# A change to a kernel

A Trainium2 kernel in raw Bass. Each change is traced through the code before it is run; then its result is given, and at the end why.

## The inputs

From the reference program:

~~~python
D_MODEL = 1024
BATCH = 1
SEQ = 512
DEPTH = 2
HEAD_DIM = 64
N_HEADS_MOBA = 8
N_HEADS_DIL = 8
N_HEADS_EVEN = N_HEADS_MOBA + N_HEADS_DIL
EVEN_WIDTH = N_HEADS_EVEN * HEAD_DIM
MOBA_BLOCK = 256
MOBA_TOPK = 3
MOBA_Q_CHUNK = 32
DIL_PAIRS = ((128, 1), (512, 4), (2048, 16))
N_HEADS_DIFF = 8
DIFF_HEAD_DIM = 64
DIFF_WIDTH = N_HEADS_DIFF * 2 * DIFF_HEAD_DIM
DIFF_Q_BLOCK = 128
DIFF_EPS = 1e-5
D_FF = 2816
CONV_WIDTH = 3
ROPE_THETA = 10000.0
NORM_EPS = 1e-6
N_EVEN = (DEPTH + 1) // 2
N_ODD = DEPTH // 2
f32 = jnp.float32
RET_HEADS = 4
RET_QK_DIM = 128
RET_V_DIM = 256
MLSTM_HEADS = 4
MLSTM_QK_DIM = 128
MLSTM_V_DIM = 256
CONV_WIDTH_2 = 4
CHUNK = 128
D_FF_2 = -(-8 * D_MODEL // (3 * 256)) * 256
ROPE_BASE = 10000.0
NORM_EPS_2 = 1e-5
DEEPNORM_ALPHA = (2 * DEPTH) ** 0.25
DEEPNORM_BETA = (8 * DEPTH) ** -0.25
RET_QK = RET_HEADS * RET_QK_DIM
RET_V = RET_HEADS * RET_V_DIM
ML_QK = MLSTM_HEADS * MLSTM_QK_DIM
ML_V = MLSTM_HEADS * MLSTM_V_DIM
def setup_inputs(seed=0):
    out = dict(first_inputs(seed))
    for name, value in second_inputs(seed + 1).items():
        if name != "x":
            out[name + "_2"] = value
    return out
def setup_inputs(seed=0):
    import zlib
    import numpy as np
    out = dict(_drawn_inputs(seed))
    spreads = {}
    factors = {'odd_lambda_q1': 3.726,
     'odd_lambda_k2': 8.0,
     'b_merge_2': 8.0,
     'conv_b_2': 8.0,
     'ret_norm_g_2': 36.179,
     'mlstm_norm_g_2': 34.876}
    for name, (base, spread) in spreads.items():
        noise = np.random.default_rng([zlib.crc32(name.encode()), seed]).standard_normal(out[name].shape)
        drawn = base * np.exp(spread * noise) if base else spread * noise
        out[name] = __import__('jax').numpy.asarray(drawn.astype(out[name].dtype))
    for name, factor in factors.items():
        out[name] = (out[name] * factor).astype(out[name].dtype)
    return out
~~~

## The kernel

This version passes the check below. Parts that the changes do not touch are left out, as marked.

~~~python
import math
from contextlib import ExitStack
import numpy as np
import concourse.bass as bass
from concourse import mybir
from concourse.alu_op_type import AluOpType as ALU
F32 = mybir.dt.float32
F32R = mybir.dt.float32r
BF16 = mybir.dt.bfloat16
ACT = mybir.ActivationFunctionType
AX_X = mybir.AxisListType.X
P = 128
S = 512
D = 1024
DT = D // P
TB = S // P
# ... lines 17 to 21 left out
DK, DV, NH2 = 128, 256, 4
DEPTH = 2
ALPHA = (2 * DEPTH) ** 0.25
LAMBDA_INIT = 0.8 - 0.6 * math.exp(-0.3 * 1)
TRI = [sum((TB - j) * P for j in range(b)) for b in range(TB)]
TRQ = [sum((j + 1) * P for j in range(b)) for b in range(TB)]
TRI_N = TB * (TB + 1) // 2 * P
# ... lines 29 to 48 left out
def weight_units():
# ... lines 50 to 54 left out
    def tm(name, layer, k, c0, c1):
# ... lines 56 to 73 left out
    for l in range(2):
        rq, rv, rg, mqk, mv, mo, ga, gb = 0, 1024, 2048, 3072, 4096, 5120, 6152, 7176
# ... lines 76 to 110 left out
K = 1024
# ... lines 112 to 123 left out
    def mark(self, flow, *keys, by=1):
        self.count[flow] = self.count.get(flow, 0) + by
        for key in keys:
            self.at[flow, key] = self.count[flow]
        return self.sem(flow), by
    def after(self, flow, key):
        value = self.at.get((flow, key), 0)
        assert value or not self.final, (flow, key)
        return self.sem(flow), value
class Counting:
    def matmul(self, *a, **k):
        return self
# ... lines 136 to 141 left out
    def wait_ge(self, sem, value):
        if value > self.passed.get(sem.name, 0):
            self.passed[sem.name] = value
            self.engine.wait_ge(sem, value)
class Memory:
    def __init__(self, nc, banks):
        self.banks = banks
        self.bank = [banks[:, b * S:(b + 1) * S] for b in range(8)]
        base = -(-nc.sbuf_base // 64) * 64
        h, big = base + 16 * K, base + 48 * K
# ... lines 152 to 158 left out
        self.w_lo = [at(f"w_lo{i}", [P, UNIT], F32R, ring + 4 * K * (RAW + HL + i)) for i in range(HL)]
        self.scr = [at(f"scratch{i}", [P, S], F32, big + 88 * K + 2 * K * i) for i in range(4)]
        small_at = [ring + 44 * K]
        def small(name, cols, dt=F32):
            t = at(name, [P, cols], dt, small_at[0])
            small_at[0] += -(-cols * (2 if dt == BF16 else 4) // 32) * 32
            assert small_at[0] <= nc.sbuf_usable_end
# ... lines 166 to 175 left out
        self.masks_f32 = at("masks_f32", [P, 6 * P], F32, big)
        self.ident_bf, self.causal_bf, self.causal_t_bf = self.masks[:, 0:P], self.masks[:, P:2 * P], self.masks[:, 2 * P:6 * P]
        self.q, self.k, self.v, self.o_hi, self.o_lo, self.prob, self.prob_t, self.rope = {}, {}, {}, {}, {}, {}, {}, {}
        for st in "ed":
            self.q[st] = at(f"q_{st}", [P, DT, S], F32, big)
            self.k[st] = at(f"k_{st}", [P, DT, S], F32, big + 16 * K)
            self.o_hi[st] = at(f"o_hi_{st}", [P, DT, S], F32R, big)
            self.o_lo[st] = at(f"o_lo_{st}", [P, DT, S], F32R, big + 16 * K)
            self.v[st] = at(f"v_{st}", [P, TB, D], F32, big + 32 * K)
            prob_at = [big + kb * K for kb in (48, 53, 58, 63, 78, 83)]
            self.prob[st] = [at(f"prob{i}_{st}", [P, TRI_N], F32, a) for i, a in enumerate(prob_at)]
            self.prob_t[st] = [at(f"probt{i}_{st}", [P, TRI_N], F32, big + (68 + 5 * i) * K) for i in range(2)]
            self.rope[st] = at(f"rope_{st}", [P, 2 * S], F32, big + 80 * K)
# ... lines 189 to 197 stand in the diff
        self.sm_hi = [two(f"sm_ret_hi{j}_", [P, TRI_N], F32R, (16 + 5 * j) * K) for j in range(2)]
# ... lines 199 to 214 stand in the diff
        self.z_lo = two("z_lo", [P, DT, S], F32R, 48 * K + 64)
        self.y_ret = two("y_ret", [P, DT, S], F32, 64 * K + 64)
        self.mix_hi = two("mix_hi", [P, DT, S], F32R, 0)
        self.mix_lo = two("mix_lo", [P, DT, S], F32R, 16 * K)
# ... lines 219 to 227 stand in the diff
        return (self.tally if st == "d" else self.scr[4 + g // (DT // 2)])[:, S - width:S]
    def sums(self, b):
        return self.bank[b][:, 0:TB * WIDE].rearrange("p (t c) -> p t c", c=WIDE)[:, :, 0]
    def col(self, m, what, i=0, n=1):
        return self.stats[:, 16 * (m % 8) + 4 * what + i:16 * (m % 8) + 4 * what + i + n]
f32 = lambda ap: ap.bitcast(F32)
# ... lines 234 to 236 left out
class Panels:
    def __init__(self, next_unit):
        self.next_unit, self.turn = next_unit, 0
    def fm(self, tiles, k_tiles, tile0=0, beside=None, within={}, hold_last=False, pairs={}):
# ... lines 241 to 266 left out
        for _ in beside:
            pass
    def tm(self, beside):
# ... lines 270 to 275 left out
        for _ in beside:
# ... lines 277 to 279 left out
class AttentionBanks:
    def __init__(self, st):
        self.st, self.beside_product, self.pairs, self.turns, self.all_scored = st, True, 0, 0, False
    def scores(self):
# ... lines 284 to 337 left out
def pe_program(e, fl, m):
    w = Once(e)
    mark, after, bank = fl.mark, fl.after, m.bank
# ... lines 341 to 352 left out
    def tile_by_tile(st, f0, banks, kt0, k_tiles, hi, lo, u, ready):
# ... lines 354 to 372 left out
        products(0, banks[0], slice(0, S)).then_inc(*mark("gemm", ("tile", st, f0)))
        for i, b in enumerate(half_banks):
            bank_is_free(b)
            done = products(1, b, HALVES[i])
            if not i:
                done.then_inc(*mark("gemm", ("half", st, f0 + 1)))
            freed[b] = ("x_new", (st, f0 + 1) if i else (st, f0 + 1, 0))
        done.then_inc(*mark("gemm", ("tile", st, f0 + 1), *[("unit", u) for u, _, _ in units]))
    def gemm_fm(st, tiles, k_tiles, hi, lo, ready, evacuated, tile0=0, beside=None, after_panel=None,
# ... lines 382 to 384 left out
        for panel in range(first, tiles // 2):
            banks = pairs.get(panel, (2 * (at["turn"] % 2), 2 * (at["turn"] % 2) + 1))
            at["turn"] += 1
            f0 = tile0 + 2 * panel
            kt = 0
            while kt < k_tiles:
# ... lines 391 to 414 left out
                mm.then_inc(*mark("gemm", ("unit", u), *[("tile", st, f0 + j) for j in range(2) if kt == k_tiles],
# ... lines 416 to 450 left out
    def gemm_two_panels(ready, panels):
        banks = []
        for _ in panels:
            banks.append([2 * (at["turn"] % 2), 2 * (at["turn"] % 2) + 1])
            at["turn"] += 1
        def products(p, u, k, kt, step):
            weight, a = ((m.w_hi, m.h_hi), (m.w_lo, m.h_hi), (m.w_hi, m.h_lo))[step]
            w.wait_ge(*after(ready[step // 2], (ready[2], kt)))
# ... lines 459 to 471 left out
        for p, (st, f0, evacuated) in enumerate(panels):
# ... lines 473 to 476 left out
            mm.then_inc(*mark("gemm", ("unit", u), ("tile", st, f0), ("tile", st, f0 + 1)))
# ... lines 478 to 503 left out
        for _ in beside:
            pass
    def gemm_tm_in_halves(st, hi, lo, ready, evacuated, beside):
        units = {}
        for group in range(4 * DT):
# ... lines 509 to 515 left out
            for step, (a, wt) in enumerate(((hi, wh), (lo, wh), (hi, wl))):
                for b in (0, 1):
# ... lines 518 to 522 left out
                    if kt == DT - 1 and step == 2:
                        mm.then_inc(*mark("gemm", ("tm", st, panel, t), *[("unit", u)] * (t == 3)))
# ... lines 525 to 529 left out
        for _ in beside:
# ... lines 531 to 534 left out
        for _ in range(n):
# ... lines 536 to 539 left out
        for tb in blocks:
# ... lines 541 to 544 left out
        for tb in blocks:
# ... lines 546 to 553 left out
        for tb in range(TB):
# ... lines 555 to 563 left out
    def attention(st):
# ... lines 565 to 567 left out
        def scores(g, i):
            b = banks.scores()
            width = (i + 1) * P
            for c in range(2):
                bank_is_free(b[c])
            w.wait_ge(*after("roped", (st + "q", g)))
            w.wait_ge(*after("roped", (st + "k", g)))
            for c in range(2):
                p0 = c * HD
                e.matmul(bank[b[c]][:, 0:width], q[p0:p0 + HD, g, i * P:(i + 1) * P], k[p0:p0 + HD, g, 0:width],
                         start=True, stop=True).then_inc(*mark("scores", (st, g, i, c)))
# ... lines 579 to 588 left out
        def values(g, kb, c):
            b, width = banks.values(g), P // results
# ... lines 591 to 610 left out
        def finish_heads(f0, f1):
            yield
            for f in range(f0, f1):
                yield
                b = banks.turn()
                w.wait_ge(*after("head_inv", f0))
# ... lines 617 to 655 left out
        for _ in finishing:
            pass
        for _ in output:
# ... lines 659 to 681 left out
    for layer, st in enumerate("ed"):
# ... lines 683 to 723 left out
    for layer in range(DEPTH):
        L = str(layer)
        st = "r" + L
        ready = ("h_hi", "h_lo", st)
        def products(kind, h, score_banks, prepare_banks):
            if kind == "m":
                b = prepare_banks[h % 2]
                w.wait_ge(*after("a_cols", L))
                bank_is_free(b)
                for tb in range(TB):
                    c = MAX_COLS + tb * NH2 + h
                    t = e.transpose(bank[b][:, tb * P:(tb + 1) * P], every_column(m.stats[:, c:c + 1]), m.ident[:, :])
                t.then_inc(*mark("row_spread", (L, h)))
# ... lines 737 to 754 stand in the diff
        def split_outputs(h):
            high, low = m.sm_hi[h % 2][layer], m.sm_lo[h % 2][layer]
            v_high, v_low = m.rv_hi[layer], m.rv_lo[layer]
            w.wait_ge(*after("v_hi", (L, 1, 3)))
            w.wait_ge(*after("v_lo", (L, 1, 3)))
            for tb in range(TB):
                b = 4 + tb
                bank_is_free(b)
                for sb in range(tb + 1):
                    block = slice(TRI[sb] + (tb - sb) * P, TRI[sb] + (tb - sb + 1) * P)
                    w.wait_ge(*after("sm_hi", (L, h, sb)))
                    w.wait_ge(*after("sm_lo", (L, h, sb)))
                    for step, (sm, v) in enumerate(((high, v_high), (high, v_low), (low, v_high))):
                        o = e.matmul(bank[b][:, 0:DV], sm[:, block], v[:, sb, h * DV:(h + 1) * DV],
                                     start=sb == 0 and step == 0, stop=sb == tb and step == 2)
                o.then_inc(*mark("outputs", ("r" + L, h, tb)))
                freed[b] = ("out_row", ("r" + L, h, tb))
        def outputs(h):
            low, v_high, v_low, cols = m.sm_ml_lo[h % 2][layer], m.mv_hi[layer], m.mv_lo[layer], DV + 2
# ... lines 774 to 840 left out
        for tb in range(TB):
            e.transpose(bank[6][:, tb * 4:tb * 4 + 4], m.row[2][layer][R, tb * P:(tb + 1) * P], m.ident[R, R])
        w.wait_ge(*after("row_max", L))
        for tb in range(TB):
            e.transpose(bank[6][:, 32 + tb * 4:36 + tb * 4], m.row[1][layer][R, tb * P:(tb + 1) * P], m.ident[R, R])
        w.wait_ge(*after("row_floor", L))
        for tb in range(TB):
# ... lines 848 to 852 left out
        def gated(kind, name):
            late = []
            def transposes():
                for f in late:
                    b = 4 + f % 4
                    bank_is_free(b)
                    w.wait_ge(*after("headnorm", (kind + L, NH2 * TB - 1)))
                    for i in range(TB):
                        turned = m.head_block(kind, layer, f // 2, i)[:, f % 2 * P:(f % 2 + 1) * P]
# ... lines 862 to 884 left out
def act_program(e, fl, m, params, x_in):
    w = Once(e)
    mark, after, bank, scr, stats = fl.mark, fl.after, m.bank, m.scr, m.stats
    at = {"unit": 0, "split": 0}
    def split_unit():
        u = at["split"]
        if u < N_UNITS:
# ... lines 892 to 895 left out
            e.activation(m.w_hi[u % HL][:, 0:n], m.raw[u % RAW][:, 0:n], ACT.Copy).then_inc(*mark("w_hi", u))
# ... lines 897 to 909 left out
    def root(st, eps, summed):
        w.wait_ge(*after("sumsq", summed))
        e.activation(stats[:, 208:212], bank[SUMSQ][:, 0:TB], ACT.Sqrt, bias=m.eps[:, eps:eps + 1],
                     scale=1.0 / D).then_inc(*mark("root", st))
    def copy_inverse(st):
        w.wait_ge(*after("spread", st))
        e.activation(m.r_bc[:, :], bank[SPREAD][:, :], ACT.Copy).then_inc(*mark("r_bc", st))
    def load_root_table():
        e.activation(stats[:, 248:249], m.ones[:, 0:1], ACT.Sqrt)
    def residual(gemm, st, k_tiles, gain):
        for tiles in walk.fm(DT, k_tiles, hold_last=not gain):
            if not gain and tiles[0][0] == DT - 2:
                load_root_table()
            if gain:
                for f, _ in tiles:
                    w.wait_ge(*after("x_new", (gemm, f)))
                    e.activation(m.h_hi[:, f, :], m.x[:, f, :], ACT.Copy, scale=m.p(gain, f)).then_inc(*mark("h_hi", (st, f)))
# ... lines 927 to 936 left out
    def attention(st):
        prob, prob_t, v = m.prob[st], m.prob_t[st], m.v[st]
        results = 2 if st == "e" else 1
        def exp(g, i):
            width = (i + 1) * P
# ... lines 942 to 947 left out
        def transpose(g, kb, c):
            b = banks.turn()
            if (kb + c) % 2 == 0:
                w.wait_ge(*after("transposed", (st, g, c, kb)))
                width = (TB - kb) * P
                e.activation(prob_t[(g * results + c) % len(prob_t)][:, TRI[kb]:TRI[kb] + width], bank[b][:, 0:width],
                             ACT.Copy).then_inc(*mark("probt_act", (st, g, c, kb)))
        def values(g):
            b = banks.values(g)
            w.wait_ge(*after("values", (st, g, results - 1)))
            if st == "e":
                e.activation(m.o_hi[st][:, g, :], bank[b][:, :], ACT.Copy).then_inc(*mark("o_hi", (st, g)))
                return
            e.activation(m.q[st][:, g, :], bank[b][:, :], ACT.Copy).then_inc(*mark("o_copy", g))
# ... lines 962 to 965 left out
        def finish_heads(f0, f1):
            yield
            for f in range(f0, f1):
# ... lines 969 to 971 left out
                e.activation(m.o_hi[st][:, f, :], scr[f % 2][:, :], ACT.Copy).then_inc(*mark("o_hi", (st, f)))
# ... lines 973 to 1001 left out
        for _ in walk.fm(DT, DT):
# ... lines 1003 to 1007 left out
        for panel, (_, t) in walk.tm_in_halves(under_values(steps, do)):
            w.wait_ge(*after("gemm", ("tm", st + "v", panel, t)))
# ... lines 1010 to 1014 left out
        for _ in finishing:
            pass
    def hidden(tag, tiles, made):
        for f, _ in tiles:
            w.wait_ge(*after(made, (tag, f)))
            e.activation(m.hid_hi[int(tag)][:, f, :], scr[2 + f % 2][:, :], ACT.Copy).then_inc(*mark("hid_hi", (tag, f)))
    def conv_ffn(tag, st):
# ... lines 1022 to 1024 left out
        def gates(tiles):
# ... lines 1026 to 1030 left out
            for f, _ in tiles:
                w.wait_ge(*after("first_tap", (tag, f)))
                e.activation(scr[f % 2][:, :], scr[f % 2][:, :], ACT.Silu).then_inc(*mark("gate_act", (tag, f)))
# ... lines 1034 to 1046 left out
    def ffn(tag, beside):
        for panel in range(FT // 2):
            next(beside, None)
            for tiles in walk.fm(2, DT, 2 * panel):
                for f, b in tiles:
# ... lines 1052 to 1054 left out
                    e.activation(scr[f % 2][:, :], bank[b][:, :], ACT.Silu).then_inc(*mark("gate_act", (tag, f)))
            for tiles in walk.fm(2, DT, 2 * panel):
                hidden(tag, tiles, "value_in")
    def layer_norm(st, gemm, k_tiles, shift, split):
        def centre():
            load_root_table()
            w.wait_ge(*after("x_sum", st))
            e.activation(m.r_bc[:, :], bank[SUM][:, :], ACT.Copy, scale=-2.0 / D).then_inc(*mark("centre", st))
# ... lines 1063 to 1068 left out
        for tiles in walk.fm(DT, k_tiles, within={2: centre, 3: squares_four_five}, hold_last=True):
# ... lines 1070 to 1082 left out
        e.activation(stats[:, 212:216], m.sums(SPREAD), ACT.Copy, scale=-1.0 / D).then_inc(*mark("mean", st))
        e.activation(stats[:, 216:220], m.sums(SPREAD), ACT.Square, scale=1.0 / D).then_inc(*mark("mean_sq", st))
# ... lines 1085 to 1099 left out
    def last_tiles(st, gain, shift):
        for b, row in ((0, m.r_bc), (1, scr[3])):
            w.wait_ge(*after("row_again", (st, b)))
            e.activation(row[:, :], bank[b][:, :], ACT.Copy).then_inc(*mark("row_copy", (st, b)))
        for f in LAST_ORDER:
            w.wait_ge(*after("x_normed" if f < ON_POOL else "scaled_pool", (st, f)))
            e.activation(m.x[:, f, :], m.x[:, f, :], ACT.Identity, bias=m.p(shift, f),
                         scale=1.0 if f < ON_POOL else m.p(gain, f)).then_inc(*mark("x_shifted", (st, f)))
    def mlstm_values_high(panel):
        for t in ML_VALUES_ORDER[panel]:
            w.wait_ge(*after("gemm", ("tm", "mv" + L, panel, t)))
            e.activation(m.mv_heads(layer, t, panel), bank[t][:, :].rearrange("p (h c) -> p h c", h=2),
# ... lines 1112 to 1118 stand in the diff
                         ACT.Copy).then_inc(*mark("sm_hi", ("m" + L, h, sb)))
    def values_high(panel):
        for t in range(TB):
            w.wait_ge(*after("gemm", ("tm", "rv" + L, panel, t)))
            e.activation(m.rv_hi[layer][:, t, panel * 512:(panel + 1) * 512], bank[t][:, :],
                         ACT.Copy).then_inc(*mark("v_hi", (L, panel, t)))
    def weights_high(h, blocks):
        for sb in blocks:
            c0, c1 = TRI[sb], TRI[sb] + (TB - sb) * P
            w.wait_ge(*after("weighted", ("r" + L, h, sb)))
            if h >= 2:
# ... lines 1130 to 1136 stand in the diff
            for first in (0, 2):
                weights_high(h, (first, first + 1))
                yield
# ... lines 1140 to 1151 stand in the diff
        if h:
            w.wait_ge(*after("weighted", ("m" + L, h - 1, TB - 1)))
        for sb in range(TB):
            bias = stats[:, 64 + sb * NH2 + h:65 + sb * NH2 + h]
            c0, width = sb * P, (TB - sb - 1) * P
            gate = e.activation(gates_t[:, TRI[sb]:TRI[sb] + P], m.r_bc[:, c0:c0 + P], ACT.Exp, bias=bias)
            if width:
                e.activation(gates_t[:, TRI[sb] + P:TRI[sb] + P + width], bank[b][:, c0 + P:S], ACT.Exp, bias=bias)
        gate.then_inc(*mark("gates", (L, h)))
    def early_gates():
# ... lines 1162 to 1174 stand in the diff
            for f in late:
                w.wait_ge(*after("z_m", (kind + L, f)))
                e.activation(m.z_hi[layer][:, f, :], scr[f % 2][:, :], ACT.Copy).then_inc(*mark("z_hi", (kind + L, f)))
            late.clear()
        for panel in range(DT // 2):
            for tiles in walk.fm(2, DT, 2 * panel):
# ... lines 1181 to 1191 left out
        for tiles in walk.fm(2, DT, 2 * panel):
# ... lines 1193 to 1208 left out
    for f in range(DT):
        w.wait_ge(*after(f"x_in{f}", 0))
        e.activation(m.h_hi[:, f, :], m.x[:, f, :], ACT.Copy, scale=m.p("even_norm", f)).then_inc(*mark("h_hi", ("e", f)))
# ... lines 1212 to 1219 left out
    for n, st in enumerate("ed"):
# ... lines 1221 to 1226 left out
    for f in range(DT):
        w.wait_ge(*after("x_normed", ("r0", f)))
        e.activation(m.h_hi[:, f, :], m.x[:, f, :], ACT.Copy).then_inc(*mark("h_hi", ("r0", f)))
    shifting = iter(())
    for layer in range(DEPTH):
        L = str(layer)
        for tiles in walk.fm(DT, DT):
            for f, b in tiles:
                w.wait_ge(*after("gemm", ("tile", "qk" + L, f)))
                if f >= 2:
# ... lines 1237 to 1242 stand in the diff
        for panel in walk.tm(early_weights()):
            values_high(panel)
        for h in range(NH2):
            if h == NH2 - 1:
                w.wait_ge(*after("gate_parts", (L, DT - 1)))
                e.activation(scr[4][:, :], bank[2][:, :], ACT.Copy).then_inc(*mark("gate_copy", L))
            outputs("r", h)
            if h + 2 < NH2:
                weights_high(h + 2, range(TB))
        w.wait_ge(*after("head_stats", ("r" + L, NH2 * TB - 1)))
        e.activation(stats[:, 32:48], stats[:, 0:32].rearrange("p (c two) -> p c two", two=2)[:, :, 1], ACT.Sqrt,
                     bias=m.eps[:, 1:2]).then_inc(*mark("head_root", "r" + L))
        R = slice(0, NH2)
        z, _, a_row, _ = [t[layer] for t in m.row]
# ... lines 1257 to 1265 left out
        for tiles in walk.fm(DT, DT):
            for f, b in tiles:
                w.wait_ge(*after("gemm", ("tile", "mqk" + L, f)))
                if f >= 2:
                    w.wait_ge(*after("mqk_tap0", (L, f - 2)))
                e.activation(scr[2 + f % 2][:, :], bank[b][:, :], ACT.Copy).then_inc(*mark("mqk_copy", (L, f)))
# ... lines 1272 to 1283 stand in the diff
        for panel in walk.tm(early_gates()):
            mlstm_values_high(panel)
        gates(2, 2)
        outputs("m", 0, (0, 1))
        mlstm_weights_high(2, (0,))
        outputs("m", 0, (2, 3))
        outputs("m", 1, (0, 1))
        gates(3, 3)
        mlstm_weights_high(2, (1, 2, 3))
        outputs("m", 1, (2, 3))
        mlstm_weights_high(3, range(TB))
# ... lines 1295 to 1298 left out
        gated("r", ACT.Silu)
# ... lines 1300 to 1304 left out
        for panel in range(DT // 2):
            merge_gates("m", panel)
            for tiles in walk.fm(2, DT, 2 * panel):
                for f, _ in tiles:
                    w.wait_ge(*after("mix_sum", (L, f)))
                    e.activation(m.mix_hi[layer][:, f, :], scr[2 + f % 2][:, :], ACT.Copy).then_inc(*mark("mix_hi", (L, f)))
        ffn(str(2 + layer), layer_norm("u" + L, "wo" + L, DT, "ln1_b" + L, True))
        shifting = layer_norm("r" + str(layer + 1), f"dn{2 + layer}", FT, "ln2_b" + L, layer < DEPTH - 1)
    last_tiles(f"r{DEPTH}", "ln2_g" + L, "ln2_b" + L)
def dve_program(e, fl, m):
    w = Once(e)
    mark, after, bank, scr, stats = fl.mark, fl.after, m.bank, m.scr, m.stats
    at = {"unit": 0, "split": 0}
    swapped = []
    def split_unit():
        u = at["split"]
        if u < N_UNITS:
            n = UNITS[u][3] * UNITS[u][5]
            w.wait_ge(*after("w_hi", u))
            e.tensor_tensor(m.w_lo[u % HL][:, 0:n], m.raw[u % RAW][:, 0:n], f32(m.w_hi[u % HL][:, 0:n]),
                            ALU.subtract).then_inc(*mark("w_lo", u))
# ... lines 1326 to 1341 left out
        for tiles in walk.fm(DT, k_tiles, hold_last=st == "r0"):
# ... lines 1343 to 1409 left out
        for tiles in walk.fm(DT, k_tiles, within={2: centre, 3: squares_four_five}, hold_last=True):
# ... lines 1411 to 1433 left out
    def low_part(st, f, gain):
        w.wait_ge(*after("h_hi", (st, f)))
        e.scalar_tensor_tensor(m.h_lo[:, f, :], m.x[:, f, :], m.p(gain, f), f32(m.h_hi[:, f, :]),
                               ALU.mult, ALU.subtract).then_inc(*mark("h_lo", (st, f)))
    def add_swapped():
        for key, f, dst, sin in swapped:
# ... lines 1440 to 1443 left out
            e.tensor_tensor(dst, dst, sw[:, :], ALU.add).then_inc(*mark("roped", (key, f)))
# ... lines 1445 to 1447 left out
        for f, _ in tiles:
# ... lines 1449 to 1452 left out
    def attention(st):
# ... lines 1454 to 1471 left out
        def scores(g, i):
            for c, b in enumerate(banks.scores()):
                n, width = 2 * g + c, (i + 1) * P
                w.wait_ge(*after("scores", (st, g, i, c)))
                w.wait_ge(*after("mask_rows_in", 2 if st == "d" else 1))
                if g == 2:
                    w.wait_ge(*after("roped", (st + "k", DT - 1)))
# ... lines 1479 to 1508 left out
        def transpose(g, kb, c):
            b = banks.turn()
            if (kb + c) % 2:
                w.wait_ge(*after("transposed", (st, g, c, kb)))
                width = (TB - kb) * P
                e.tensor_copy(prob_t[(g * results + c) % len(prob_t)][:, TRI[kb]:TRI[kb] + width],
                              bank[b][:, 0:width]).then_inc(*mark("probt_dve", (st, g, c, kb)))
        def values(g):
            w.wait_ge(*after("o_hi", (st, g)))
            e.tensor_tensor(m.o_lo[st][:, g, :], bank[banks.values(g)][:, :], f32(m.o_hi[st][:, g, :]),
                            ALU.subtract).then_inc(*mark("o_lo", (st, g)))
# ... lines 1520 to 1525 left out
        def finish_heads(f0, f1):
            def head_low(f):
                w.wait_ge(*after("o_hi", (st, f)))
                e.tensor_tensor(m.o_lo[st][:, f, :], scr[f % 2][:, :], f32(m.o_hi[st][:, f, :]),
                                ALU.subtract).then_inc(*mark("o_lo", (st, f)))
# ... lines 1531 to 1546 left out
        def lambdas():
# ... lines 1548 to 1555 left out
            e.tensor_tensor(stats[:, 204:205], stats[:, 203:204], stats[:, 202:203],
                            ALU.subtract).then_inc(*mark("lam_difference", 0))
# ... lines 1558 to 1596 left out
        for panel, (t, _) in walk.tm_in_halves(beside_values(steps), late=True):
            w.wait_ge(*after("gemm", ("tm", st + "v", panel, t)))
# ... lines 1599 to 1603 left out
        for _ in finishing:
# ... lines 1605 to 1626 left out
    def hidden_low(tag, tiles):
        for f, _ in tiles:
            w.wait_ge(*after("hid_hi", (tag, f)))
            e.tensor_tensor(m.hid_lo[int(tag)][:, f, :], scr[2 + f % 2][:, :], f32(m.hid_hi[int(tag)][:, f, :]),
                            ALU.subtract).then_inc(*mark("hid_lo", (tag, f)))
# ... lines 1632 to 1659 left out
    def layer_norm(st, gain, shift, split):
# ... lines 1661 to 1664 left out
        e.scalar_tensor_tensor(stats[:, 220:224], m.sums(SUMSQ), 1.0 / D, stats[:, 216:220],
                               ALU.mult, ALU.subtract).then_inc(*mark("var", st))
# ... lines 1667 to 1672 left out
        for f in range(DT + 1 if split else ON_POOL):
# ... lines 1674 to 1681 left out
            if f and split:
                g = f - 1
                w.wait_ge(*after("h_hi", (st, g)))
                e.scalar_tensor_tensor(m.h_lo[:, g, :], m.x[:, g, :], m.p(shift, g), f32(m.h_hi[:, g, :]),
                                       ALU.add, ALU.subtract).then_inc(*mark("h_lo", (st, g)))
    def mlstm_values_low(panel, blocks):
        for t in blocks:
            w.wait_ge(*after("v_hi", ("m" + L, panel, t)))
            e.tensor_tensor(m.mv_lo[layer][:, t, panel * 512:(panel + 1) * 512].rearrange("p (h c) -> p h c", h=2),
                            bank[t][:, :].rearrange("p (h c) -> p h c", h=2), f32(m.mv_heads(layer, t, panel)),
                            ALU.subtract).then_inc(*mark("v_lo", ("m" + L, panel, t)))
    def mlstm_weights_low(h, blocks):
        for sb in blocks:
            c0, c1 = TRI[sb], TRI[sb] + (TB - sb) * P
            w.wait_ge(*after("sm_hi", ("m" + L, h, sb)))
            e.tensor_tensor(m.sm_ml_lo[h % 2][layer][:, c0:c1], m.sm_m[h % 2][layer][:, c0:c1],
                            f32(m.sm_ml_hi[layer][h % 2][sb]), ALU.subtract).then_inc(*mark("sm_lo", ("m" + L, h, sb)))
    def values_low(panel):
        for t in range(TB):
            columns = slice(panel * 512, (panel + 1) * 512)
            w.wait_ge(*after("v_hi", (L, panel, t)))
            e.tensor_tensor(m.rv_lo[layer][:, t, columns], bank[t][:, :], f32(m.rv_hi[layer][:, t, columns]),
                            ALU.subtract).then_inc(*mark("v_lo", (L, panel, t)))
    def weights(h, blocks, score_banks):
        for sb in blocks:
            width = (TB - sb) * P
# ... lines 1708 to 1710 left out
            w.wait_ge(*after("roped", (L, DT - 1)))
            w.wait_ge(*after("scores", ("r" + L, h, sb)))
            e.scalar_tensor_tensor(m.sm_r[h % 2][layer][:, TRI[sb]:TRI[sb] + width],
                                   bank[score_banks[sb % len(score_banks)]][:, 0:width], DK ** -0.5, m.decay[layer][:, h, 0:width],
                                   ALU.mult, ALU.mult).then_inc(*mark("weighted", ("r" + L, h, sb)))
    def weights_low(h, blocks):
        for sb in blocks:
            c0, c1 = TRI[sb], TRI[sb] + (TB - sb) * P
# ... lines 1719 to 1726 stand in the diff
            weights(h, (0, 1), (4, 5))
            yield
            weights_low(h, (0, 1))
            weights(h, (2, 3), (4, 5))
            yield
            weights_low(h, (2, 3))
    def head_sums(kind, h, blocks):
        for tb in blocks:
            c = h * TB + tb
            six = stats[:, 224 + 6 * (c % 4):230 + 6 * (c % 4)]
            w.wait_ge(*after("out_row", (kind + L, h, tb)))
            if c >= 4:
                w.wait_ge(*after("head_stats", (kind + L, c - 4)))
            e.bn_stats(six, m.head_block(kind, layer, h, tb)).then_inc(*mark("head_six", (kind + L, c)))
# ... lines 1741 to 1750 left out
    def products(h, score_banks, prepare_banks):
# ... lines 1752 to 1756 left out
        for sb in range(TB):
            width = (TB - sb) * P
            w.wait_ge(*after("gates", (L, h)))
            w.wait_ge(*after("scores", ("m" + L, h, sb)))
            if h >= 2:
                w.wait_ge(*after("outputs", ("m" + L, h - 2, TB - 1)))
            e.scalar_tensor_tensor(m.sm_m[h % 2][layer][:, TRI[sb]:TRI[sb] + width], bank[score_banks[sb % len(score_banks)]][:, 0:width], DK ** -0.5,
                                   m.gates_t[layer][:, TRI[sb]:TRI[sb] + width],
                                   ALU.mult, ALU.mult).then_inc(*mark("weighted", ("m" + L, h, sb)))
            if sb % 2:
                yield
    def begin():
# ... lines 1769 to 1775 stand in the diff
        mlstm_values_low(1, ML_VALUES_ORDER[1][1:])
        for _ in third:
            pass
        next(fourth)
        mlstm_weights_low(2, (0,))
        head_sums("m", 0, range(TB))
        next(fourth)
        mlstm_weights_low(2, (1, 2, 3))
        for _ in fourth:
            pass
        mlstm_weights_low(3, range(TB))
        for h in (1, 2, 3):
            head_sums("m", h, range(TB))
    def normalise_heads(kind):
# ... lines 1790 to 1792 left out
        for c in range(NH2 * TB):
            h, tb = c // TB, c % TB
            y = m.head_block(kind, layer, h, tb)
            e.tensor_scalar(y, y, stats[:, 2 * c:2 * c + 1], stats[:, 32 + c:33 + c],
                            ALU.subtract, ALU.mult).then_inc(*mark("headnorm", (kind + L, c)))
    def gate_rows():
        R = slice(0, NH2)
# ... lines 1800 to 1804 left out
        e.scalar_tensor_tensor(lf, z, 0.0, tmp, ALU.min, ALU.subtract).then_inc(*mark("row_f", L))
# ... lines 1806 to 1811 left out
        e.tensor_tensor(a_row, a_row, big_f, ALU.subtract).then_inc(*mark("row_a", L))
# ... lines 1813 to 1817 left out
        e.tensor_tensor(z, lf, big_f, ALU.subtract).then_inc(*mark("row_floor", L))
# ... lines 1819 to 1825 left out
    def gated(kind):
        late = []
        def z_tiles():
# ... lines 1829 to 1837 left out
            for f in late:
                w.wait_ge(*after("z_hi", (kind + L, f)))
                e.tensor_tensor(m.z_lo[layer][:, f, :], scr[f % 2][:, :], f32(m.z_hi[layer][:, f, :]),
                                ALU.subtract).then_inc(*mark("z_lo", (kind + L, f)))
# ... lines 1842 to 1848 left out
        for _ in walk.fm(2, DT, 2 * panel):
            pass
        for tiles in walk.fm(2, DT, 2 * panel):
# ... lines 1852 to 1856 left out
    def merge_mlstm(panel):
        for _ in walk.fm(2, DT, 2 * panel):
            pass
        for tiles in walk.fm(2, DT, 2 * panel):
# ... lines 1861 to 1871 left out
            for f, _ in tiles:
                w.wait_ge(*after("mix_hi", (L, f)))
                e.tensor_tensor(m.mix_lo[layer][:, f, :], scr[2 + f % 2][:, :], f32(m.mix_hi[layer][:, f, :]),
                                ALU.subtract).then_inc(*mark("mix_lo", (L, f)))
# ... lines 1876 to 1892 left out
    for n, st in enumerate("ed"):
# ... lines 1894 to 1899 left out
    for f in range(DT + 1):
# ... lines 1901 to 1904 left out
            e.scalar_tensor_tensor(m.x[:, f, :], m.x[:, f, :], m.p("final_norm", f), bank[SPREAD][:, :],
                                   ALU.mult, ALU.mult).then_inc(*mark("x_normed", ("r0", f)))
        if f:
            g = f - 1
            w.wait_ge(*after("h_hi", ("r0", g)))
            e.tensor_tensor(m.h_lo[:, g, :], m.x[:, g, :], f32(m.h_hi[:, g, :]), ALU.subtract).then_inc(*mark("h_lo", ("r0", g)))
# ... lines 1911 to 1919 stand in the diff
        normalise_heads("r")
# ... lines 1921 to 1926 stand in the diff
        mv_ones = m.mv_hi[layer][:, :, :].rearrange("p t (h c) -> p t h c", h=NH2)[:, :, :, DV:DV + 2]
        e.memset(f32(mv_ones), 1.0)
        for panel in walk.tm(begin()):
            mlstm_values_low(panel, ML_VALUES_ORDER[panel][:1] if panel else range(TB))
        finish()
        den, floor, wide = stats[:, 48:64], stats[:, 80:96], stats[:, 96:112]
        signed_den, by_head = m.tm["m"][layer][:, :, :, DV], wide.rearrange("p (h t) -> p h t", h=NH2)
        w.wait_ge(*after("out_row", ("m" + L, NH2 - 1, TB - 1)))
        w.wait_ge(*after("head_stats", ("m" + L, NH2 * TB - 1)))
# ... lines 1936 to 1942 left out
        e.tensor_tensor(stats[:, 32:48], stats[:, 0:32].rearrange("p (c two) -> p c two", two=2)[:, :, 1], wide,
# ... lines 1944 to 1955 left out
        layer_norm("r" + str(layer + 1), "ln2_g" + L, "ln2_b" + L, layer < DEPTH - 1)
def pool_program(e, fl, m, params, tables):
    w = Once(e)
    mark, after, scr = fl.mark, fl.after, m.scr
# ... lines 1960 to 1966 left out
    for n, st in enumerate("ed"):
# ... lines 1968 to 1975 left out
        else:
            e.dma_start(m.tally[:, :], rows[0]).then_inc(*mark("mask_rows_in", 2, by=16))
            for f0, f1 in HEAD_BATCHES.values():
                inv_head = m.stats[:, 128 + TB * f0:128 + TB * f1]
                w.wait_ge(*after("head_sums", f1 - 1))
                e.tensor_tensor(inv_head, inv_head, m.eps[:, 2:3].to_broadcast([P, TB * (f1 - f0)]), ALU.pow).then_inc(*mark("head_inv", f0))
    for layer in range(DEPTH):
        L = str(layer)
# ... lines 1984 to 1995 left out
def sp_program(e, fl, m, weights, x_in, y_out):
    w = Once(e)
    mark, after, scr = fl.mark, fl.after, m.scr
# ... lines 1999 to 2015 left out
    def swap(key, copied, half, before):
        for tiles in walk.fm(DT, DT):
            for f, _ in tiles:
                i = f % 2
                w.wait_ge(*after(copied, (key, f)))
                if f >= 2:
                    w.wait_ge(*after("roped", (key, f - 2)))
                elif before:
                    w.wait_ge(*after("roped", (before, DT - 2 + f)))
# ... lines 2025 to 2030 left out
        for _ in walk.fm(tiles, k_tiles):
            pass
    for _ in range(2):
# ... lines 2034 to 2036 left out
    for _ in range(2 * RAW - 2):
# ... lines 2038 to 2041 left out
        for _ in walk.tm(iter(())):
# ... lines 2043 to 2046 left out
    for layer in range(DEPTH):
        swap(str(layer), "rope_copy", DK // 2, None)
        for _ in walk.tm(iter(())):
            pass
        through(DT, DT)
        for _ in walk.tm(iter(())):
            pass
        for _ in range(7):
# ... lines 2055 to 2057 left out
    for f in LAST_ORDER:
        w.wait_ge(*after("x_shifted", (f"r{DEPTH}", f)))
# ... lines 2060 to 2094 left out
    for kind in range(3):
# ... lines 2096 to 2120 left out
    for name, layer, k0, nk, c, w in weight_units():
# ... lines 2122 to 2127 left out
    tiles = lambda v: v.reshape(-1, P).T
# ... lines 2129 to 2138 left out
        L = str(l)
# ... lines 2140 to 2162 left out
~~~

## The check

Each version is built for the chip and then run in the instruction-level simulator with its race detector on. The run must end, and the outputs must be finite and agree with the reference within bounds. A version can fail by a data race, a semaphore race, a deadlock, NaN or inf, wrong values, a read of memory that it has not written, or a refusal by the build. The simulator fills memory that was never written with NaN and refuses most reads of bytes that still belong to an earlier tile.

## Change 1, to the kernel above

~~~diff
--- before.py
+++ after.py
@@ -189,9 +189,11 @@
         self.hid_hi = [at(f"hid_hi_{i}", [P, FT, S], F32R, big) for i in range(4)]
         self.hid_lo = [at(f"hid_lo_{i}", [P, FT, S], F32R, big + 44 * K) for i in range(4)]
         two = lambda name, shape, dt, offset: [at(f"{name}{i}", shape, dt, big + offset) for i in range(DEPTH)]
-        self.tm = {"r": two("ret_tm", [P, TB, D], F32, 0), "m": two("ml_tm", [P, NH2, TB, DV + 1], F32, 16 * K)}
-        self.rq = two("rq", [P, NH2, S], F32, 32 * K)
-        self.rk = two("rk", [P, NH2, S], F32, 40 * K)
+        self.tm = {"r": two("ret_tm", [P, NH2, TB, DV], F32, 0), "m": two("ml_tm", [P, NH2, TB, DV + 1], F32, 16 * K)}
+        self.rqk = two("rqk", [P, DT, S], F32, 32 * K)
+        self.rqk_lo = two("rqk_lo", [P, DT, S], F32R, 32 * K)
+        rqk_hi = [two(f"rqk_hi{f}_", [P, S], F32R, f % NH2 * 4 * K + f // NH2 * 2 * K) for f in range(DT)]
+        self.rqk_hi = [[tile[i] for tile in rqk_hi] for i in range(DEPTH)]
         self.rv_hi = two("rv_hi", [P, TB, D], F32R, 48 * K)
         self.rv_lo = two("rv_lo", [P, TB, D], F32R, 64 * K)
         self.rope2 = two("rope2_", [P, 2 * S], F32, 28 * K)
@@ -199,16 +201,18 @@
         self.sm_lo = [two(f"sm_ret_lo{j}_", [P, TRI_N], F32R, (26 + 62 * j) * K) for j in range(2)]
         self.sm_r = [two(f"sm_ret{j}_", [P, TRI_N], F32, (26 + 62 * j) * K) for j in range(2)]
         self.decay = two("decay", [P, NH2, S], F32, 80 * K)
-        self.mqk = two("mqk", [P, DT, S], F32, 64 * K)
+        self.mqk_hi = two("mqk_hi", [P, DT, S], F32R, 64 * K)
+        mqk_lo = [two(f"mqk_lo{f}_", [P, S], F32R, 16 * K + -(-(f % NH2) * TB * (DV + 1) // 8) * 32 + f // NH2 * 2 * K) for f in range(DT)]
+        self.mqk_lo = [[tile[i] for tile in mqk_lo] for i in range(DEPTH)]
         self.mv_hi = two("mv_hi", [P, TB, NH2 * (DV + 2)], F32R, 32 * K + 64)
         self.mv_lo = two("mv_lo", [P, TB, D], F32R, 80 * K)
         self.sm_m = [two(f"sm_ml{j}_", [P, TRI_N], F32, 48 * K + 512 + 5 * K * j) for j in range(2)]
         self.sm_ml_lo = [two(f"sm_ml_lo{j}_", [P, TRI_N], F32R, 48 * K + 512 + 5 * K * j) for j in range(2)]
-        even = two("sm_ml_hi0_", [P, TRI_N], F32R, 27 * K + 64)
-        odd = [two(f"sm_ml_hi1_{sb}_", [P, (TB - sb) * P], F32R, at_byte)
-               for sb, at_byte in enumerate((64 * K, 72 * K, 66 * K, 73 * K + 512))]
-        self.sm_ml_hi = [[[even[i][:, TRI[sb]:TRI[sb] + (TB - sb) * P] for sb in range(TB)],
-                          [odd[sb][i][:, :] for sb in range(TB)]] for i in range(DEPTH)]
+        own = small_at[0] - big
+        places = (64 * K, 72 * K, 66 * K, 73 * K + 512), (74 * K, own, 67 * K, own + 3 * S)
+        assert big + own + 4 * S <= nc.sbuf_usable_end
+        blocks = [[two(f"sm_ml_hi{j}_{sb}_", [P, (TB - sb) * P], F32R, at_byte) for sb, at_byte in enumerate(places[j])] for j in range(2)]
+        self.sm_ml_hi = [[[blocks[j][sb][i][:, :] for sb in range(TB)] for j in range(2)] for i in range(DEPTH)]
         self.gates_t = two("gates_t", [P, TRI_N], F32, 58 * K + 512)
         self.row = [two(f"row{j}_", [NH2, S], F32, (80 + 2 * j) * K) for j in range(4)]
         self.z_hi = two("z_hi", [P, DT, S], F32R, 32 * K + 64)
@@ -219,9 +223,7 @@
     def mv_heads(self, layer, t, panel):
         return self.mv_hi[layer][:, t, :].rearrange("p (h c) -> p h c", h=NH2)[:, 2 * panel:2 * panel + 2, 0:DV]
     def head_block(self, kind, layer, h, tb):
-        if kind == "m":
-            return self.tm[kind][layer][:, h, tb, 0:DV]
-        return self.tm[kind][layer][:, tb, h * DV:(h + 1) * DV]
+        return self.tm[kind][layer][:, h, tb, 0:DV]
     def p(self, name, i=0, n=1):
         return self.par[:, PARAMS[name][0] + i:PARAMS[name][0] + i + n]
     def mask_row(self, st, g, width):
@@ -737,18 +739,23 @@
                 freed[b] = ("gates", (L, h))
             yield
             if kind == "r":
-                q_h, k_h = m.rq[layer][:, h, :], m.rk[layer][:, h, :]
-                w.wait_ge(*after("roped", (L, h)))
-                w.wait_ge(*after("roped", (L, NH2 + h)))
+                q_hi, k_hi = m.rqk_hi[layer][h], m.rqk_hi[layer][NH2 + h]
+                q_lo, k_lo = m.rqk_lo[layer][:, h, :], m.rqk_lo[layer][:, NH2 + h, :]
+                for f in (h, NH2 + h):
+                    w.wait_ge(*after("rqk_hi", (L, f)))
+                    w.wait_ge(*after("rqk_lo", (L, f)))
             else:
-                q_h, k_h = m.mqk[layer][:, h, :], m.mqk[layer][:, NH2 + h, :]
-                w.wait_ge(*after("mqk", (L, h)))
-                w.wait_ge(*after("mqk", (L, NH2 + h)))
+                q_hi, k_hi = m.mqk_hi[layer][:, h, :], m.mqk_hi[layer][:, NH2 + h, :]
+                q_lo, k_lo = m.mqk_lo[layer][h], m.mqk_lo[layer][NH2 + h]
+                for f in (h, NH2 + h):
+                    w.wait_ge(*after("mqk_hi", (L, f)))
+                    w.wait_ge(*after("mqk_lo", (L, f)))
             for sb in range(TB):
                 b, width = score_banks[sb % len(score_banks)], (TB - sb) * P
                 bank_is_free(b)
-                e.matmul(bank[b][:, 0:width], k_h[:, sb * P:(sb + 1) * P], q_h[:, sb * P:S],
-                         start=True, stop=True).then_inc(*mark("scores", (kind + L, h, sb)))
+                for step, (k, q) in enumerate(((k_hi, q_hi), (k_hi, q_lo), (k_lo, q_hi))):
+                    s = e.matmul(bank[b][:, 0:width], k[:, sb * P:(sb + 1) * P], q[:, sb * P:S], start=step == 0, stop=step == 2)
+                s.then_inc(*mark("scores", (kind + L, h, sb)))
                 freed[b] = ("weighted", (kind + L, h, sb))
                 if sb % 2:
                     yield
@@ -1112,7 +1119,7 @@
                          ACT.Copy).then_inc(*mark("v_hi", ("m" + L, panel, t)))
     def mlstm_weights_high(h, blocks):
         for sb in blocks:
-            w.wait_ge(*after("weighted", ("m" + L, h, TB - 1 if (h, sb) == (1, 2) else sb)))
+            w.wait_ge(*after("weighted", ("m" + L, 1, TB - 1) if h == 1 or (h, sb) == (0, 2) else ("m" + L, h, sb)))
             if h >= 2:
                 w.wait_ge(*after("outputs", ("m" + L, h - 2, TB - 1)))
             e.activation(m.sm_ml_hi[layer][h % 2][sb], m.sm_m[h % 2][layer][:, TRI[sb]:TRI[sb] + (TB - sb) * P],
@@ -1130,7 +1137,12 @@
                 w.wait_ge(*after("outputs", ("r" + L, h - 2, TB - 1)))
             e.activation(m.sm_hi[h % 2][layer][:, c0:c1], m.sm_r[h % 2][layer][:, c0:c1],
                          ACT.Copy).then_inc(*mark("sm_hi", (L, h, sb)))
+    def turned_high(f0):
+        for f in range(max(f0, 0), f0 + 2):
+            w.wait_ge(*after("roped", (L, f)))
+            e.activation(m.rqk_hi[layer][f][:, :], m.rqk[layer][:, f, :], ACT.Copy).then_inc(*mark("rqk_hi", (L, f)))
     def early_weights():
+        turned_high(DT - 2)
         yield
         for h in range(2):
             yield
@@ -1140,12 +1152,8 @@
     def outputs(kind, h, blocks=range(TB)):
         for tb in blocks:
             w.wait_ge(*after("outputs", (kind + L, h, tb)))
-            if kind == "m":
-                e.activation(m.tm[kind][layer][:, h, tb, :], bank[4 + tb][:, 0:DV + 1],
-                             ACT.Copy).then_inc(*mark("out_row", (kind + L, h, tb)))
-            else:
-                e.activation(m.head_block(kind, layer, h, tb), bank[4 + tb][:, 0:DV],
-                             ACT.Copy).then_inc(*mark("out_row", (kind + L, h, tb)))
+            e.activation(m.tm[kind][layer][:, h, tb, :], bank[4 + tb][:, 0:DV + (kind == "m")],
+                         ACT.Copy).then_inc(*mark("out_row", (kind + L, h, tb)))
     def gates(h, b):
         gates_t = m.gates_t[layer]
         w.wait_ge(*after("gate_mask", (L, h)))
@@ -1162,13 +1170,14 @@
         yield
         for h in range(2):
             gates(h, 6 + h)
-            for _ in range(2):
-                yield
+            yield
+            yield
             if h == 0:
                 yield
-            mlstm_weights_high(h, range(TB))
-            if h:
-                yield
+                mlstm_weights_high(0, (0, 1, 3))
+        mlstm_weights_high(0, (2,))
+        mlstm_weights_high(1, range(TB))
+        yield
     def gated(kind, func):
         late = []
         def split_z():
@@ -1237,6 +1246,7 @@
                     w.wait_ge(*after("cos", (L, f - 2)))
                     w.wait_ge(*after(f"halves_swapped{f % 2}", (L, f - 2)))
                 e.activation(scr[f % 2][:, :], bank[b][:, :], ACT.Copy).then_inc(*mark("rope_copy", (L, f)))
+            turned_high(tiles[0][0] - 2)
             next(shifting, None)
         for _ in shifting:
             pass
@@ -1272,12 +1282,16 @@
             for f, _ in tiles:
                 w.wait_ge(*after("mqk_copy", (L, f)))
                 if f >= 2:
-                    w.wait_ge(*after("mqk", (L, f - 2)))
+                    w.wait_ge(*after("mqk_hi", (L, f - 2)))
+                    w.wait_ge(*after("mqk_lo", (L, f - 2)))
                 e.activation(scr[f % 2][:, :], scr[2 + f % 2][:, :], ACT.Identity, bias=m.p("mconv_b" + L, f),
                              scale=m.p("mconv_w" + L, 3 * DT + f)).then_inc(*mark("mqk_tap3", (L, f)))
             for f, _ in tiles:
                 w.wait_ge(*after("mqk_tap0", (L, f)))
-                e.activation(m.mqk[layer][:, f, :], scr[f % 2][:, :], ACT.Silu).then_inc(*mark("mqk", (L, f)))
+                e.activation(scr[f % 2][:, :], scr[f % 2][:, :], ACT.Silu).then_inc(*mark("mqk", (L, f)))
+            for f, _ in tiles:
+                w.wait_ge(*after("mqk", (L, f)))
+                e.activation(m.mqk_hi[layer][:, f, :], scr[f % 2][:, :], ACT.Copy).then_inc(*mark("mqk_hi", (L, f)))
         w.wait_ge(*after("a_cols", L))
         e.activation(stats[:, 80:96].rearrange("p (h t) -> p t h", h=NH2), bank[6][:, 16:32].rearrange("p (t h) -> p t h", t=TB),
                      ACT.Exp).then_inc(*mark("floor", L))
@@ -1719,8 +1733,14 @@
             w.wait_ge(*after("sm_hi", (L, h, sb)))
             e.tensor_tensor(m.sm_lo[h % 2][layer][:, c0:c1], m.sm_r[h % 2][layer][:, c0:c1],
                             f32(m.sm_hi[h % 2][layer][:, c0:c1]), ALU.subtract).then_inc(*mark("sm_lo", (L, h, sb)))
+    def turned_low(f0):
+        for f in range(max(f0, 0), f0 + 2):
+            w.wait_ge(*after("rqk_hi", (L, f)))
+            e.tensor_tensor(m.rqk_lo[layer][:, f, :], m.rqk[layer][:, f, :], f32(m.rqk_hi[layer][f][:, :]),
+                            ALU.subtract).then_inc(*mark("rqk_lo", (L, f)))
     def begin_retention():
         add_swapped()
+        turned_low(DT - 2)
         yield
         for h in range(2):
             yield
@@ -1769,7 +1789,8 @@
         yield
         for h in range(2):
             yield from products(h, (4, 5), (6, 7))
-            mlstm_weights_low(h, range(TB))
+        mlstm_weights_low(0, range(TB))
+        mlstm_weights_low(1, range(TB))
     def finish():
         third, fourth = (products(h + 2, LAST_SCORES[h], (2, 3)) for h in range(2))
         next(third)
@@ -1911,9 +1932,10 @@
     for layer in range(DEPTH):
         L = str(layer)
         rope = m.rope2[layer]
-        turned = lambda f: (m.rq if f < NH2 else m.rk)[layer][:, f % NH2, :]
+        turned = lambda f: m.rqk[layer][:, f, :]
         for tiles in walk.fm(DT, DT):
             times_cos(L, tiles, turned, rope, "rope_copy")
+            turned_low(tiles[0][0] - 2)
         for panel in walk.tm(begin_retention()):
             values_low(panel)
         finish_retention()
@@ -1921,6 +1943,10 @@
         gate_rows()
         for tiles in walk.fm(DT, DT):
             mqk_taps(tiles)
+            for f, _ in tiles:
+                w.wait_ge(*after("mqk_hi", (L, f)))
+                e.tensor_tensor(m.mqk_lo[layer][f][:, :], scr[f % 2][:, :], f32(m.mqk_hi[layer][:, f, :]),
+                                ALU.subtract).then_inc(*mark("mqk_lo", (L, f)))
         w.wait_ge(*after("row_columns", L))
         e.tensor_copy(stats[:, MAX_COLS:MAX_COLS + NH2 * TB], bank[6][:, 32:32 + NH2 * TB])
         e.tensor_copy(stats[:, 64:80], bank[6][:, 0:16]).then_inc(*mark("a_cols", L))
~~~

### Trace

1. Hunks in order.
 - Layout: `ret_tm` becomes [P, NH2, TB, DV]. `rq`/`rk` become `rqk` with `rqk_lo` at the same bytes, and eight `rqk_hi` tiles go in 0–16K.
 - `mqk` becomes `mqk_hi` at 64K, with eight `mqk_lo` tiles in 16K–32K+64. The `sm_ml_hi` blocks move to `places` and to 2 KiB after the small area.
 - `head_block` loses its branch.
 - PE `products`: three float32r products per score block; new waits on `rqk_*` and `mqk_*`.
 - ACT: `mlstm_weights_high` wait rule, `turned_high`, merged `outputs`, reordered `early_gates`, an extra copy to `mqk_hi`.
 - DVE: `turned_low`, `mqk_lo` subtraction, later `mlstm_weights_low(0)`.

2. `rqk_hi` placement, `f % NH2 * 4 * K + f // NH2 * 2 * K`: f=0 at 0, f=4 at 2K, f=1 at 4K, f=7 at 14K–16K. Head h of the new `ret_tm` is TB*DV*4 = 4096 bytes at 4K*h, exactly tiles h and h+4. Does `outputs("r", h)` overwrite a tile still wanted? It waits `outputs`, which PE marks after the scores of h, and PE waited `rqk_lo` for both tiles before them. The DVE reads and PE reads of head h are therefore ahead of the write; heads 2 and 3 lie elsewhere. The TensorE page of the Trainium skill states that MATMULs start and complete in program order, so one PE mark covers the earlier reads.

3. Earlier content of 0–16K is `hid_hi` of the preceding FFN. ACT writes `rqk_hi` after `roped`, which follows `gemm ("tile", "qk"+L, f)`, itself later on PE than the down projection. Ordered.

4. `turned_high` and `turned_low`, first trip: f0 = -2 gives `range(0, 0)`, nothing. Tiles (2,3): f0 = 0, f = 0, 1. Tiles (6,7): f = 4, 5. Then `turned_high(DT - 2)` takes 6, 7 at the start of `early_weights`, beside `add_swapped(); turned_low(DT - 2)`. All eight are covered.

5. Can this lock? At (2,3) ACT issues `rope_copy` 2 and 3 first, then waits `roped` 0 and 1. DVE issues those inside `times_cos` for (2,3), whose inputs are `rope_copy` 2, 3 and swaps of 0, 1; only then does it wait `rqk_hi` 0, 1. No cycle between these bodies. The exact place of `add_swapped` in `times_cos` is left out, but both placements work. Mutual waits inside one body also occur at `mqk_copy`/`mqk_tap0`, through the same walker, so weight splitting is level there.

6. In-place `rqk_lo` over `rqk`: DVE waits `rqk_hi`, so ACT's read is over; the output covers its own input exactly, element for element, and not at a shift. The Vector page's hazard concerns partial overlap. PE reads only after `rqk_lo`.

7. `mqk_lo` offsets: ceil(n*1028/8)*32 is 0, 4128, 8224, 12352. Pairs end at 4096, 8224, 12320, 16448. `ml_tm` heads are 4112 bytes: 0–4112, 4112–8224, 8224–12336, 12336–16448. Each pair sits inside its own head, so `outputs("m", h)` destroys only tiles h and h+4, after their scores.

8. `mqk_lo` lands on `sm_ret_hi` and `sm_ret_lo` (16K–31K). DVE reaches it after `normalise_heads("r")`, whose operands in stats 32–47 come from `head_root`, which ACT makes after `head_stats` 15, hence after the last `out_row` and PE's last retention product. `mqk_hi` at 64K over `rv_lo` is behind the same chain on ACT.

9. Scratch for mqk: Silu writes `scr[f % 2]` in place, ACT waits `mqk`, copies, DVE waits `mqk_hi` and subtracts. Tile f+2's `mqk_tap3` waits both `mqk_hi` and `mqk_lo` of f. DVE's `mqk_lo` for (0,1) precedes its taps for (2,3), so ACT's wait is met. `mv_lo` later covers scr, but DVE writes it after `v_hi`, behind ACT's copies.

10. Scores: start on step 0, stop on step 2, one bank, `then_inc` on the last. Operands are all F32R tensors written by ACT Copy or DVE subtract. The dropped lo*lo term is second order. Width at sb=3 is 128. Legal and accurate.

11. `sm_ml_hi` blocks against `mqk_hi` tiles (2K each from 64K): head 0 sb0 at 64–66K is tile 0, sb1 at 72–73.5K and sb3 at 73.5–74K are tile 4, sb2 at 66–67K is tile 1. Head 1: 74–76K is tile 5, 67–68K is tile 1, the rest in `own` (1536 + 512 bytes = 4S). Tiles 2, 3, 6, 7 are untouched. Head 1 and (0,2) wait `weighted` (1,3), after all scores of both heads.

12. Is (0,0) safe? It overwrites q of head 0 and waits only `weighted` (0,0), while scores (0,1) to (0,3) still read tile 0. The direct wait does not close it. `early_gates` runs: yield; gates 0; yield; yield; yield; then blocks (0,1,3). They are the fifth segment. PE's head-0 products need a spread segment and two score segments, so they fall among the first. If a panel is four units, ACT has by then run `mlstm_values_high(0)`, which waits `gemm ("tm", "mv"+L, 0, t)`, marked on PE after those scores. The step spacing in `Panels.tm` and in PE's token-major product is left out; the eight segments of `early_gates` suit two panels of four, which supports that order but does not print it.

13. Order of `sm_hi`: ACT issues 0, 1, 3, then 2 after `weighted` (1,3). DVE now calls `mlstm_weights_low(0)` after both `products`, so it does not hold back `weighted` (1,3). Had it stayed between, it would lock. `gates(1)` waits `weighted` (0,3), available. Each block of `sm_m[0]` is kept until DVE writes `sm_ml_lo[0]` over the same bytes, after its wait on that block's `sm_hi`; head 2 waits `outputs` 0. Heads 2 and 3 reuse the blocks after `outputs` h-2.

14. `bank[4 + tb][:, 0:DV + (kind == "m")]` is 256 or 257 columns, matching both `tm` shapes. The `own` assert needs 2 KiB of the small area's slack; that total cannot be formed from the printed lines.

15. Forecast: no certain fault stands. The riskiest access is ACT's write of block (0,0) over q of head 0; it rests on `mlstm_values_high(0)` waiting for the panel's `gemm` mark before the fifth segment. A data race there is the main alternative, a failed space assert a distant second. Passing is expected.

Verdict before the run: it passes the check (chance of passing: 75 in 100).

### Result

The version failed with a data race.

~~~text
RaceCondition: Single-core race (core 0)
WRITE(sm_ml_hi0_0_0_188) without proper synchronization with prior op READ(mqk_hi0_158) which is PE instruction #6199, but this WRITE is only synchronized with PE instructions through #6193.
Prior Instruction I-18312 :  PE Matmult out=[dt.float32@banks_set+2560:[[4096, 128], [1, 128]]] in=[dt.float32r@mqk_hi0_158_set+384:[[4096, 128], [1, 128]], dt.float32r@mqk_lo4_0_168_set+384:[[512, 128], [1, 128]]] start_tensor_calc=False stop_tensor_calc=True tile_size=(128, 128) tile_position=(0, 0)  update:S[scores]++1
Current Instruction I-3941 : ACT Activation wait:S[weighted]>=17 out=[dt.float32r@sm_ml_hi0_0_0_188_set:[[512, 128], [1, 512]]] in=[dt.float32@sm_ml0_0_180_set:[[1280, 128], [1, 512]], 0, 1, 0] func=ActivationFunctionType.Copy  update:S[sm_hi]++1
~~~

## Trying a fix

Step 12 found the missing direct wait: `weighted>=17` is 16 retention marks plus (0,0), while PE #6199 is head 0's sb=3, step 2, beyond #6193. Block (0,1) likewise covers `mqk_hi` tile 4, read at sb=2 and 3. Both need `weighted` (0,3).

~~~diff
--- before.py
+++ after.py
@@ -1120,5 +1120,5 @@
     def mlstm_weights_high(h, blocks):
         for sb in blocks:
-            w.wait_ge(*after("weighted", ("m" + L, 1, TB - 1) if h == 1 or (h, sb) == (0, 2) else ("m" + L, h, sb)))
+            w.wait_ge(*after("weighted", ("m" + L, 1 if (h, sb) == (0, 2) else h, TB - 1 if h < 2 else sb)))
             if h >= 2:
                 w.wait_ge(*after("outputs", ("m" + L, h - 2, TB - 1)))
~~~

`weighted` (0,3) follows the last head-0 score mark, so every read of tiles 0 and 4 precedes blocks (0,0) and (0,1). Block (0,2) and head 1 keep `weighted` (1,3). No new lock is expected: the same ACT call already waits (0,3) for block 3, and DVE reads `sm_hi` only after both `products`. The remaining risk is a race elsewhere that this early stop hid, perhaps in the moved tiles or left-out lines. Chance of passing: 88 in 100.

The patched version passed the check.

The pass confirms that the reported race is gone and that the longer wait does not lock; the patched version was not run on a chip. It cures the fault and gives up the early copies of head 0's blocks 0 and 1. "Both need `weighted` (0,3)" is false for block (0,1): it covers columns 0 to 383 of tile 4, and sb=3 reads from 384, so `weighted` (0,2) would do.

## Why change 1 failed

A write over an operand that another engine reads needs a wait that implies the last read of the bytes it covers. The TensorE page states that MATMULs complete in program order, so a mark made after the last score block covers the earlier ones. Before the change head 0's blocks stood at `27 * K + 64`, away from `mqk`. On a chip nothing orders this write after that read either, so wrong scores are possible (not run).

The trace in hindsight. Step 12 went wrong. It rightly said "The direct wait does not close it", then closed the suspicion with "If a panel is four units" and segments that "suit two panels of four". No printed line gives that order. The printed code showed the open edge: `("m" + L, h, sb)` for (0,0), set against `q[:, sb * P:S]` read for every sb. `freed[b] = ("weighted", ...)` even holds sb=2 back until the mark that releases ACT.

The step also overlooked block (0,1), which waited only `weighted` (0,1) while scores (0,2) read columns 256 to 383 of tile 4. The message does not name that pair; the patched version covers it. Step 15 named the right access as the main alternative. Steps 2, 7 and 13 recount correctly.

To carry over. When a block is moved onto an operand that several score blocks read, require a wait that implies the last read of the bytes it covers, and do not accept cover from an interleaving whose spacing is not printed.
